# A change to a kernel

A Trainium2 kernel in raw Bass. Each change is traced through the code before it is run; then its result is given, and at the end why.

## The inputs

From the reference program:

~~~python
D_MODEL = 1024
BATCH = 1
SEQ = 256
DEPTH = 1
N_META = 16
DN_HEADS = 4
DN_HEAD_DIM = 128
DN_WIDTH = DN_HEADS * DN_HEAD_DIM
DN_CONV = 4
DN_CHUNK = 64
SB_HEADS = 8
SB_HEAD_DIM = 64
SB_WIDTH = SB_HEADS * SB_HEAD_DIM
SB_BLOCK = 128
N_BRANCH = 2
IN_COLS = 4 * DN_WIDTH + 2 * DN_HEADS + 3 * SB_WIDTH + N_BRANCH * D_MODEL
SPLIT_POINTS = [3 * DN_WIDTH, 4 * DN_WIDTH, 4 * DN_WIDTH + DN_HEADS, 4 * DN_WIDTH + 2 * DN_HEADS,
                4 * DN_WIDTH + 2 * DN_HEADS + 3 * SB_WIDTH]
COL_DN_V0 = 2 * DN_WIDTH
COL_SB_V0 = 4 * DN_WIDTH + 2 * DN_HEADS + 2 * SB_WIDTH
N_GROUPS = 4
EXPERTS_PER_GROUP = 8
TOP_K_IN_GROUP = 2
EXPERT_FF = 256
DEEPNORM_ALPHA = (2.0 * DEPTH) ** 0.25
DEEPNORM_BETA = (8.0 * DEPTH) ** -0.25
LN_EPS = 1e-5
RMS_EPS = 1e-6
DEPTH_2 = 2
N_MIXERS = 3
N_HEADS = 8
HEAD_DIM = D_MODEL // N_HEADS
ROT_DIM = HEAD_DIM // 4
ROPE_THETA = 500000.0
MOBA_BLOCK = 256
MOBA_TOPK = 3
Q_CHUNK = 16
POOL_WINDOWS = (2, 4, 8, 16)
CONV_WIDTH = 3
def setup_inputs(seed=0):
    out = dict(first_inputs(seed))
    for name, value in second_inputs(seed + 1).items():
        if name != "x":
            out[name + "_2"] = value
    return out
def setup_inputs(seed=0):
    import zlib
    import numpy as np
    out = dict(_drawn_inputs(seed))
    spreads = {}
    factors = {'b_gate': 8.0,
     'dn_norm_g': 7.009,
     'router_group_b': 8.0,
     'router_expert_b': 8.0,
     'norm_mix_2': 4.647,
     'norm_final_2': 22.976,
     'norm_mlp_2': 7.479,
     'pool_scale_2': 8.0}
    for name, (base, spread) in spreads.items():
        noise = np.random.default_rng([zlib.crc32(name.encode()), seed]).standard_normal(out[name].shape)
        drawn = base * np.exp(spread * noise) if base else spread * noise
        out[name] = __import__('jax').numpy.asarray(drawn.astype(out[name].dtype))
    for name, factor in factors.items():
        out[name] = (out[name] * factor).astype(out[name].dtype)
    return out
~~~

## The kernel

This version passes the check below. Parts that the changes do not touch are left out, as marked.

~~~python
import math
import numpy as np
import concourse.bass as bass
from concourse import mybir
F32 = mybir.dt.float32
F32R = mybir.dt.float32r
I32 = mybir.dt.int32
ALU = mybir.AluOpType
ACT = mybir.ActivationFunctionType
AX = mybir.AxisListType
P = 128
D = 1024
KD = D // P
SEQ = 256
NT = SEQ // P
META = 16
L = META + SEQ
# ... lines 18 to 28 left out
FF = 256
CAP = 32
QUADS = NG * NE * CAP // P
PAIR = 2 * P
SPILL = P
# ... lines 34 to 45 left out
SLOTS = 4
# ... lines 47 to 50 left out
UNIT = 4096
# ... lines 52 to 65 left out
    same = (r // 32 == q // 32) & (r % 32 < META) & (q % 32 < META)
# ... lines 67 to 92 left out
def build(nc, t):
    lay, const_w = const_layout()
    mm, tr = nc.tensor.matmul, nc.tensor.transpose
    act = nc.scalar.activation
    tt, ts, stt = nc.vector.tensor_tensor, nc.vector.tensor_scalar, nc.vector.scalar_tensor_tensor
    placed = {}
    def sb(name, shape, dt=F32):
        placed[name] = -(-nc.sbuf_base // 32) * 32
        return nc.alloc_sbuf_tensor(name, shape, dt)
    def parts(name, of, col, cols):
        return nc.alloc_sbuf_tensor_at(name, [P, cols], F32R, offset=placed[of] + 4 * col)[:, :]
    def f32(ap):
        return ap.bitcast(F32)
    named = {}
    def S(name):
        if name not in named:
            named[name] = nc.alloc_semaphore(name)
        return named[name]
# ... lines 111 to 117 left out
    B = [nc.alloc_psum_tensor(f"bank{i}", [P, 512], F32)[:, :] for i in range(8)]
    ring = sb("ring", [P, SLOTS, UNIT])
    cst = sb("cst", [P, const_w])
    params = sb("params", [P, 4, D])
    X0 = sb("X0", [P, NT, D])
    X1 = sb("X1", [P, 2 * NT, D])
    X2 = sb("X2", [P, NT * D])
    xT = sb("xT", [P, KD, L])
# ... lines 126 to 128 left out
    arena = sb("arena", [P, 19456])
    taken = {"arena": 0, "small": 0}
    def reg(cols):
        a = taken["arena"]
        taken["arena"] += cols
        assert taken["arena"] <= 19456, taken
        return arena[:, a:a + cols]
# ... lines 136 to 143 left out
    def cube(ap, c):
        return ap.rearrange("p (c i) -> p c i", c=c)
    HALF_U = UNIT // 2
    wlo = cube(parts("w_lo", "ring", 0, SLOTS * UNIT), SLOTS)
    xmeta = X2[0:META, 0:D]
    cwr = X2[:, D:D + P]
    first_hi = [parts("first_hi0", "params", 0, UNIT), parts("first_hi1", "arena", 14144, UNIT)]
    inTH, inTL = [cube(parts(n, "X1", a * KD * L, KD * L), KD) for a, n in enumerate(("in_hi", "in_lo"))]
    conv_out = cube(reg(12 * L), 12)
    sbT = cube(reg(8 * L), 8)
    sbv = cube(reg(3 * 512), 3)
    zs = cube(reg(NT * 512), NT)
    phase = taken["arena"]
    raw = cube(reg(12 * (L + 3)), 12)
    sq = cube(reg(8 * L), 8)
    taken["arena"] = phase
    AT, XI, XIT, TM, LM, LB, kdec, vb = [cube(reg(NM * P), NM) for _ in range(8)]
    QKT = cube(reg(8 * P), 8)
    kTm, vTm = reg(P), reg(P)
# ... lines 163 to 173 left out
    taken["arena"] = phase
    Z = reg(5120)
    SP = reg(5120)
    Z0, Z1, ZM = cube(Z[:, 0:2048], 8), cube(Z[:, 2048:3072], 8), cube(Z[0:META, 3072:5120], 8)
    SP0, SP1, SPM = cube(SP[:, 0:2048], 8), cube(SP[:, 2048:3072], 8), cube(SP[0:META, 3072:5120], 8)
    low_at = taken["arena"] - 5120
    SPL = parts("sp_lo", "arena", low_at, 3072)
    SPH = parts("sp_hi0", "arena", 12 * L, 2048), parts("sp_hi1", "arena", 0, 1024)
# ... lines 182 to 194 stand in the diff
    xs_spill = cube(reg(KD * SPILL), KD)
    ysb = X1[:, 2, :]
    hTs, sg, hid = X1[:, 3, 0:512], X1[:, 3, 512:512 + FF], X1[:, 3, 768:768 + FF]
    lg = cube(reg(2 * 36), 2)
    gl, exl = lg[:, :, 0:NG], lg[:, :, NG:36].rearrange("p t (g e) -> p t g e", g=NG)
    two = lambda: reg(2)
    mx, gs, gp, top1, top2, w1, w2, spill_rank, spill_w = [two() for _ in range(9)]
    gd, oh, g4 = [cube(reg(2 * NG), 2) for _ in range(3)]
    sl, sl2, oh1, oh2, e8, cmb, both = [cube(reg(2 * NE), 2) for _ in range(7)]
    picked, member, weight = [reg(2 * 32).rearrange("p (t g e) -> p t g e", t=2, g=NG) for _ in range(3)]
    outside, rank, tmp = [cube(reg(2 * 32), 2) for _ in range(3)]
    counts, over, pick = reg(32), reg(32), reg(32)
    n_over, c_max, flag_, lift, ovf = reg(1), reg(1), reg(1), reg(1), reg(2)
    assert taken["arena"] <= SPARE, taken
    ovi = sb("ovi", [P, 2], I32)
    taken["arena"] = 0
    qk = cube(reg(NT * 2 * D), NT)
    vv = cube(reg(NT * D), NT)
    qkT = cube(reg(16 * SEQ), 16)
    sc_ = cube(reg(AT_H * 3 * P), AT_H)
    pT = cube(reg(AT_H * 3 * P), AT_H)
    rope_t = [pT[:, 4:8, 0:256].rearrange("p (a h) d -> p a (h d)", a=4)[:, a, 0:256].rearrange("p (h d) -> p h d", h=16) for a in range(4)]
    bands = reg(12 * P).rearrange("p (g b t) -> p g b t", g=4, b=3)
    causal = reg(3 * P)
    taken["arena"] = 18852
    cosine, sine, ang, turn = [cube(reg(2 * HALF), 2) for _ in range(4)]
    posf = reg(2)
    posi = sb("posi", [P, 2], I32)
    mxs, sums = cube(arena[:, 18820:18836], 2), cube(arena[:, 18836:18852], 2)
    taken["arena"] = 0
    hidH, hidL = [parts(n, "arena", c, 2 * 4 * SEQ).rearrange("p (a c t) -> p a c t", a=2, c=4) for n, c in (("hidden_hi", 0), ("hidden_lo", 2048))]
    xTL = cube(parts("xT_lo", "X1", NT * D, KD * SEQ), KD)
    whi = cube(parts("w_hi", "arena", 6144, 2 * UNIT), 2)
    relu_t = cube(arena[:, 18304:18304 + 2 * 512], 2)
    turned_x = cube(arena[:, 14336:14336 + 2 * SEQ], 2)
    xTH = cube(parts("xT_hi", "xT", 0, KD * L), KD)
    gates = X1[:, :, :].rearrange("p (t b) d -> p t b d", t=NT)
# ... lines 232 to 234 left out
    by_feature = {n: vecs[:, 12 * CONV + i * KD:12 * CONV + (i + 1) * KD] for i, n in enumerate(VECTORS)}
# ... lines 236 to 248 left out
    ident = C("ident")
# ... lines 250 to 259 left out
    for i, (col, count) in enumerate([(0, 4), (512, 8), (1024, 12), (COL_SB, 16), (COL_SB + 512, 20), (COL_SB + 1024, 23),
                                      (COL_Z, 25)] + [(COL_G + 512 * i, 27 + 2 * i) for i in range(4)]):
        unit(wide(w_in, col), "proj", count)
    unit(wide(t["w_branch_dn"][0], 0, D, 4), "branch", 4)
    unit(wide(t["w_branch_sb"][0], 0, D, 4), "branch", 8)
    unit(wide(t["w_out"][0], 0), "mixed", 2)
    unit(wide(t["w_out"][0], 512), "mixed", 4)
    U_MOE = len(units)
    wg, wu, wd = t["expert_w_gate"][0], t["expert_w_up"][0], t["expert_w_down"][0]
    MOE_UNITS = 6 * QUADS
    MOE_SLOTS = 7
# ... lines 271 to 286 stand in the diff
        return 6 * q + (2 if s_ is None and q >= 2 else 0)
    def moe_loads(q, part):
        g, e0 = q // 2, 4 * (q % 2)
        if part < 4:
            return [(i * HALF_U, w[g, e0 + part].rearrange("(p k) n -> p (k n)", k=KD)) for i, w in enumerate((wg, wu))]
        return [(i * HALF_U, wd[g, e0 + 2 * (part - 4) + i].rearrange("(p k) n -> p (k n)", k=2)) for i in range(2)]
    def spill_loads(expert, part):
        pick_ = lambda w: w.rearrange("g e d n -> (g e) d n")[bass.ds(expert, 1)]
        if part == 0:
            return [(i * HALF_U, pick_(w).rearrange("a (p k) n -> p (a k n)", k=KD)) for i, w in enumerate((wg, wu))]
        half_ = pick_(wd).rearrange("a (p k) n -> p (a k n)", k=2)
        return [(i * D, half_[:, i * D:(i + 1) * D]) for i in range(2)]
    PASSES = SEQ // CAP
    def total(s_, main, per, c):
        return c if s_ is None else s_ * per + (main + c)
    def place(s_, q):
        return ORDER.index(q) if s_ is None else q
    def nth(s_, q):
        return total(s_, QUADS + 1, QUADS, place(s_, q) + 1)
    def up_count(s_, q):
        return total(s_, FIRST, MOE_UNITS, moe_unit(s_, q) + (4 if q < SPILLED else 1))
    def down_count(s_, q):
        return up_count(s_, q) + (2 if q < SPILLED else 1)
    def gather_index(s_, p, b):
        if s_ is not None:
            return 4 * p + b
        return b if p == 0 else 4 * p + 2 + b
    def pair_made(s_, p):
        return total(s_, 5, 4, p + 1 if s_ is not None or p == 0 else p + 2)
    U_TWO = len(units)
# ... lines 317 to 331 left out
    U_POOL = len(units)
# ... lines 333 to 369 left out
    def _(sp):
        def load(u, wait=True):
            if u >= SLOTS and wait:
                sp.wait_ge(S(freed[u - SLOTS][0]), freed[u - SLOTS][1])
            for a, k, src in units[u]:
                n = src.shape[2]
                sp.dma_start(slot(u)[:, a:a + k * n].rearrange("p (k n) -> p k n", k=k), src).then_inc(S(f"landed{u % SLOTS}"), 16)
        sp.dma_start(cst[:, 0:first_const], t["consts"][:, 0:first_const]).then_inc(S("cst_in"), 16)
        for i in range(NT):
            sp.dma_start(X0[:, i, :], t["x"][0, i * P:(i + 1) * P, :]).then_inc(S(f"x{i}_in"), 16)
        sp.dma_start(xmeta[:, :], t["meta_tokens"]).then_inc(S("meta_in"), 16)
        load(0)
        load(1)
        sp.dma_start(cst[:, first_const:], t["consts"][:, first_const:]).then_inc(S("squares_in"), 16)
        for u in range(2, U_TWO):
            load(u)
# ... lines 386 to 402 stand in the diff
        for j in FIRST_USE:
            moe_load(None, j, moe_loads(j // 6, j % 6))
        for q in ORDER:
            if q == SPILLED:
                sp.wait_ge(S("over_made"), 1)
# ... lines 408 to 414 stand in the diff
                for q in range(QUADS):
                    for part in range(6):
                        moe_load(s_, 6 * q + part, moe_loads(q, part))
            sp.wait_ge(S("moe_unit"), MOE_UNITS * PASSES + 2)
        for u in range(U_TWO, len(units)):
            if u < U_TWO + SLOTS:
                sp.wait_ge(S("moe_unit"), FIRST - 6 + (u - U_TWO))
            load(u, u >= U_TWO + SLOTS)
        for i in range(NT):
            sp.wait_ge(S("out_made"), 1 + i)
            sp.dma_start(t["out"][0, i * P:(i + 1) * P, :], X1[:, i, :]).then_inc(S("stored"), 16)
        sp.wait_ge(S("stored"), 16 * NT)
    @block.gpsimd
    def _(pool):
# ... lines 429 to 462 left out
        for what, name in ((SP, "sp_made"), (Z, "w_made")):
            pool.wait_ge(S(name), 1 if what is SP else 2)
# ... lines 465 to 470 left out
        pool.wait_ge(S("moe_unit"), FIRST)
# ... lines 472 to 478 left out
    def _(pe):
# ... lines 480 to 496 left out
        tr(B[2][:, 0:P], cwr[:, :], ident).then_inc(S("ba_psum"), 1)
# ... lines 498 to 589 left out
        for i, part in enumerate(PARTS):
# ... lines 591 to 595 left out
        for i, part in enumerate(PARTS):
# ... lines 597 to 616 left out
        tr(B[5][:, P:2 * P], vTm, ident).then_inc(S("chunk_psum"), 1)
# ... lines 618 to 805 left out
        for half in range(2):
            landed(pe, 13 + half)
            for i in range(NT):
                for k in range(KD):
                    if n == 0 and k % 2 == 0:
                        turned(0, k // 2)
                    last = mm(B[n], xT[:, k, i * P:(i + 1) * P], slab(13 + half, k), start=(k == 0), stop=(k == KD - 1))
                last.then_inc(S("mixed"), 1)
                n += 1
        keep_going(4)
        turn(X0, "xhat", 0, "four_psum")
# ... lines 817 to 823 left out
        def carry(i):
            for k in range(KD):
                mm(B[2 * i + k // 4][:, (k % 4) * P:(k % 4 + 1) * P], xs[:, k, i * P:(i + 1) * P], ident, start=(k % 4 == 0), stop=False)
# ... lines 827 to 831 left out
        of = lambda i: member[:, i].rearrange("p g e -> p (g e)")
        mm(B[4][:, 0:32], C("strict"), of(0), start=True, stop=True)
        mm(B[4][:, 32:64], C("strict"), of(1), start=True, stop=False)
        mm(B[4][:, 32:64], C("ones"), of(0), start=False, stop=True)
        mm(B[4][:, 64:96], C("ones"), of(0), start=True, stop=False)
        mm(B[4][:, 64:96], C("ones"), of(1), start=False, stop=True).then_inc(S("router_psum"), 1)
        def gathered(s_, n):
            name = "xs_act" if n % 2 == 0 else "xs_dve"
            pe.wait_ge(S(name), total(s_, 9, 8, n // 2 + 1))
        def gather(s_, p):
            pe.wait_ge(S("sel_made"), pair_made(s_, p))
            for b in range(4):
                if b == 3:
# ... lines 845 to 867 stand in the diff
                moe_landed(s_, j + e)
            w_ = [moe_slot(s_, j + e).rearrange("p (b k n) -> p b k n", b=2, k=KD) for e in range(4)]
            for k in range(KD):
                if q % 2 == 0 and k % 2 == 0:
                    gathered(s_, gather_index(s_, q // 2, k // 2))
                for e in range(4):
                    last = mm(cube(B[4][CAP * e:CAP * (e + 1), :], 2), xs[:, k, (q % 2) * P + CAP * e:(q % 2) * P + CAP * (e + 1)], w_[e][:, :, k, :], start=(k == 0), stop=(k == KD - 1))
                    if k == KD - 1:
                        last.then_inc(S("moe_unit"), 1)
        def up_spill():
            j = moe_unit(None, SPILLED)
            moe_landed(None, j)
            w_ = moe_slot(None, j).rearrange("p (b k n) -> p b k n", b=2, k=KD)
            gathered(None, 4)
            gathered(None, 5)
            for k in range(KD):
                last = mm(cube(B[4], 2), xs_spill[:, k, :], w_[:, :, k, :], start=(k == 0), stop=(k == KD - 1))
            last.then_inc(S("moe_unit"), 1)
        def turn_hidden(s_, q):
            pe.wait_ge(S("hid"), nth(s_, q))
            for k in range(2):
                tr(B[4][:, k * P:(k + 1) * P], hid[:, k * P:(k + 1) * P], ident)
            pe.wait_ge(S("sel_weighed"), 2 if q == SPILLED else pair_made(s_, q // 2))
            for i in range(NT):
                picks = selw_spill[:, i, :] if q == SPILLED else selw[:, i, (q % 2) * P:(q % 2 + 1) * P]
                last = tr(B[4][:, (2 + i) * P:(3 + i) * P], picks, ident)
            last.then_inc(S("hT_psum"), 1)
        def down_quad(s_, q):
            pe.wait_ge(S("hT_out"), nth(s_, q))
            j = moe_unit(s_, q) + 4
            for i in range(2):
                moe_landed(s_, j + i)
            w_ = [moe_slot(s_, j + e // 2)[:, (e % 2) * HALF_U:(e % 2 + 1) * HALF_U] for e in range(4)]
            for half in range(2):
                for k in range(2):
                    for e in range(4):
                        at = slice(CAP * e, CAP * (e + 1))
                        last = mm(B[6 + half][at, :], hTs[:, k * P + CAP * e:k * P + CAP * (e + 1)], w_[e][:, k * D + half * 512:k * D + (half + 1) * 512], start=(k == 0), stop=(k == 1))
            last.then_inc(S("moe_unit"), 2)
        def down_spill():
# ... lines 908 to 910 left out
            for half in range(2):
                for k in range(2):
                    last = mm(B[6 + half], hTs[:, k * P:(k + 1) * P], moe_slot(None, j)[:, k * D + half * 512:k * D + (half + 1) * 512], start=(k == 0), stop=(k == 1))
            last.then_inc(S("moe_unit"), 1)
# ... lines 915 to 917 left out
        def scatter(s_, q, first, final):
            y_copied(s_, q)
            for i in range(NT):
                for half in range(2):
                    last = mm(B[2 * i + half], hTs[:, (2 + i) * P:(3 + i) * P], ysb[:, half * 512:(half + 1) * 512], start=first, stop=final)
                    if final:
                        last.then_inc(S("scat"), 1)
        def experts(s_, order):
            gather(s_, 0)
            for n, q in enumerate(order):
# ... lines 928 to 937 left out
                if q == 0 and s_ is None:
# ... lines 939 to 941 left out
                if n and not last_one:
                    scatter(s_, order[n - 1], n == 1 and s_ is not None, False)
                turn_hidden(s_, q)
                if q == 0 and s_ is None:
# ... lines 946 to 949 left out
                    gathered(s_, gather_index(s_, q // 2 + 1, 2))
                if q == SPILLED:
                    down_spill()
# ... lines 953 to 959 stand in the diff
        flag = pe.value_load(ovi[0:1, 0:1], min_val=0, max_val=1)
        with pe.If(flag):
            pe.wait_ge(S("moe_out"), 8)
            with pe.Fori(0, PASSES - 1) as s_:
# ... lines 964 to 970 stand in the diff
            for u in range(6):
                w_hi, w_lo = whi[:, u % 2, :], wlo[:, (U_TWO + u) % SLOTS, :]
                pe.wait_ge(S("split_hi"), SPLIT0 + 2 * u + 2)
                for i in range(NT):
# ... lines 975 to 978 left out
                    for k in range(KD):
                        if u == 0 and k % 2 == 0:
                            pe.wait_ge(S("xT_split"), k // 2 + 1)
                        for i_ in (range(NT) if u == 0 else (i,)):
                            for x_ in (xTH, xTL):
                                mm(B[(2 * u + i_) % 4], x_[:, k, i_ * P:(i_ + 1) * P], w_hi[:, k * 512:(k + 1) * 512], start=(k == 0 and x_ is xTH), stop=False)
# ... lines 985 to 998 left out
            for g in range(8):
# ... lines 1000 to 1003 left out
                for j in range(2):
                    for i in range(NT):
                        last = tr(B[4 + g % 4][:, (2 * j + i) * P:(2 * j + i + 1) * P], qk[:, i, (2 * g + j) * P:(2 * g + j + 1) * P], ident)
# ... lines 1007 to 1092 left out
        def from_first(c):
            at, x_ = (c % 2) * SEQ, X1[:, 0, c * P:(c + 1) * P]
# ... lines 1095 to 1116 left out
    def _(sc):
        line = Line(sc, "act_line")
        def four_copies(call):
            for b in (0, 2):
                sc.wait_ge(S("four_psum"), 4 * call + b + 1)
                act(xT[:, 2 * b:2 * b + 2, 0:SEQ], cube(B[4 + b], 2), ACT.Copy).then_inc(S("turned_act"), 1)
# ... lines 1123 to 1139 left out
        for k in range(0, KD, 2):
            sc.wait_ge(S("xT_psum"), k + 1)
            act(xT[:, k, :], B[4 + k % 4][:, 0:L], ACT.Identity, scale=by_feature["emb_g"][:, k:k + 1], bias=by_feature["emb_b"][:, k:k + 1]).then_inc(S("xT_act"), 1)
        def first_split(u):
# ... lines 1144 to 1146 left out
            for i in range(2):
                half = slice(i * HALF_U, (i + 1) * HALF_U)
                act(first_hi[u % 2][:, half], slot(u)[:, half], ACT.Copy).then_inc(S("split_hi"), 1)
        sc.wait_ge(S("xT_act"), 4)
        sc.wait_ge(S("xT_dve"), 4)
        act(flat(inTH), flat(xT), ACT.Copy).then_inc(S("xT_act"), 1)
# ... lines 1153 to 1155 left out
        for c in range(N_DN):
            sc.wait_ge(S("proj"), c + 1)
            act(raw[:, c, 3:3 + L], B[c % 4][:, 0:L], ACT.Copy).then_inc(S("proj_out"), 1)
# ... lines 1159 to 1173 left out
        for c in range(8):
            sc.wait_ge(S("proj"), N_DN + c + 1)
            act(sbT[:, c, :], B[(N_DN + c) % 4][:, 0:L], ACT.Copy, scale=(SB_D ** -0.5 if c < 4 else 1.0)).then_inc(S("proj_out"), 1)
# ... lines 1177 to 1188 left out
        for i, part in enumerate(PARTS):
# ... lines 1190 to 1202 left out
        act(vb[:, 8, :], B[5][:, P:2 * P], ACT.Copy, scale=BE[:, 8:9]).then_inc(S("chunk_act"), 1)
# ... lines 1204 to 1210 left out
        act(vnew[:, 0, :], B[0][:, 0:P], ACT.Copy).then_inc(S("v_out"), 1)
# ... lines 1212 to 1215 left out
        for i in range(NT):
# ... lines 1217 to 1222 left out
            act(flat(vnew), B[1], ACT.Copy).then_inc(S("v_out"), 1)
        for g in range(4):
            sc.wait_ge(S("z_psum"), g + 7)
            act(ZM[:, 2 * g:2 * g + 2, :], cube(B[(7, 0, 1, 2)[g]][0:META, :], 2), ACT.Copy).then_inc(S("zm_out"), 1)
# ... lines 1227 to 1235 left out
        for f, kw in ((ACT.Abs, {}), (ACT.Exp, {"scale": -1.0}), (ACT.Ln, {"bias": None})):
            src, srm = (Z[:, 0:3072], Z[0:META, 3072:5120]) if f is ACT.Abs else (SP[:, 0:3072], SP[0:META, 3072:5120])
# ... lines 1238 to 1240 left out
            if f is ACT.Ln:
# ... lines 1242 to 1244 left out
        for n in range(8):
# ... lines 1246 to 1249 left out
            if n in (3, 4):
                sc.wait_ge(S("masked"), 2)
                half = n - 3
                act(SPH[half], SP[:, 2048 * half:2048 + 1024 * half], ACT.Copy).then_inc(S("sp_ln"), 1)
        for i in range(NT):
            sc.wait_ge(S("mix_psum"), i + 1)
            act(odT[:, :, i * P:(i + 1) * P], cube(B[6 + i], 4), ACT.Copy).then_inc(S("branch_in"), 1)
# ... lines 1257 to 1261 left out
        act(Z[0:META, 3072:5120], Z[0:META, 3072:5120], ACT.Exp).then_inc(S("w_made"), 1)
        for i in range(NT):
            sc.wait_ge(S("mix_psum"), i + 3)
            act(osT[:, 2 * i:2 * i + 2, :], cube(B[6 + i], 2), ACT.Copy).then_inc(S("branch_in"), 1)
# ... lines 1266 to 1281 stand in the diff
        act(w2, w2, ACT.Exp).then_inc(S("router_act"), 1)
        def gathered(s_, n, dst, bk, k0):
            sc.wait_ge(S("xs_psum"), total(s_, 18, 16, n + 1))
            for j in range(dst.shape[1]):
# ... lines 1286 to 1291 left out
        def quad(s_, q):
            sc.wait_ge(S("moe_unit"), up_count(s_, q))
# ... lines 1294 to 1296 left out
            if q == 0 and s_ is None:
# ... lines 1298 to 1301 left out
            act(hTs, B[4], ACT.Copy).then_inc(S("hT_out"), 1)
            sc.wait_ge(S("moe_unit"), down_count(s_, q))
            act(ysb[:, 0:512], B[6], ACT.Copy).then_inc(S("y_act"), 1)
        def experts(s_, order):
            gather(s_, 0)
            for q in order:
                quad(s_, q)
                if s_ is None and q == 3:
# ... lines 1310 to 1318 left out
        def hi_halves(u, n):
            for i in range(2):
                half = slice(i * HALF_U, (i + 1) * HALF_U)
                act(whi[:, n % 2, half], slot(u)[:, half], ACT.Copy).then_inc(S("split_hi"), 1)
# ... lines 1323 to 1341 left out
        def deviation2(r, i, ready, count):
            line(mean_square(r, i, ready, count))
            act(std2[:, 2 * r + i:2 * r + i + 1], sq2[:, 2 * r + i:2 * r + i + 1], ACT.Sqrt, scale=1.0 / D, bias=C("eps6")).then_inc(S("std2"), 1)
# ... lines 1345 to 1352 left out
        for n in range(12):
# ... lines 1354 to 1356 left out
            act(dst, B[n % 4], ACT.Copy, scale=inv2[:, i:i + 1]).then_inc(S("qkv_out"), 1)
            if i == 1 and u < 4:
                qkv_hi(u + 2)
        for g in range(0, 8, 2):
            sc.wait_ge(S("att_psum"), g + 1)
            act(flat(qkT[:, 2 * g:2 * g + 2, :]), B[4 + g % 4], ACT.Copy).then_inc(S("qkT_act"), 1)
# ... lines 1363 to 1415 left out
    def _(dve):
        line = Line(dve, "dve_line")
        def four_copies(call):
            for b in (1, 3):
                dve.wait_ge(S("four_psum"), 4 * call + b + 1)
                nc.vector.tensor_copy(xT[:, 2 * b:2 * b + 2, 0:SEQ], cube(B[4 + b], 2)).then_inc(S("turned_dve"), 1)
# ... lines 1422 to 1455 left out
        for k in range(1, KD, 2):
            dve.wait_ge(S("xT_psum"), k + 1)
            ts(xT[:, k, :], B[4 + k % 4][:, 0:L], by_feature["emb_g"][:, k:k + 1], by_feature["emb_b"][:, k:k + 1], ALU.mult, ALU.add).then_inc(S("xT_dve"), 1)
        def first_low(u):
            for i in range(2):
                half = slice(i * HALF_U, (i + 1) * HALF_U)
                dve.wait_ge(S("split_hi"), 2 * u - 1 + i)
                tt(wlo[:, u % SLOTS, half], slot(u)[:, half], f32(first_hi[u % 2][:, half]), ALU.subtract).then_inc(S("split_lo"), 1)
        dve.wait_ge(S("xT_act"), 5)
        dve.wait_ge(S("xT_dve"), 4)
        tt(flat(inTL), flat(xT), f32(flat(inTH)), ALU.subtract).then_inc(S("xT_dve"), 1)
# ... lines 1467 to 1511 left out
        tt(KF, DL, DEC, ALU.subtract).then_inc(S("dec_out"), 1)
        rowbank = (B[4], B[6], B[7])
        for i, part in enumerate(PARTS):
# ... lines 1515 to 1520 left out
        for i, part in enumerate(PARTS):
# ... lines 1522 to 1533 left out
        ts(kdec[:, 8, :], B[5][:, 0:P], KF[:, 8:9], None, ALU.mult).then_inc(S("chunk_dve"), 1)
        dve.wait_ge(S("lb_made"), 3)
        for i, part in enumerate(PARTS):
# ... lines 1537 to 1548 left out
        for lv in range(INNER):
# ... lines 1550 to 1553 left out
            for i, part in enumerate(level_parts(lv)):
# ... lines 1555 to 1561 left out
                tt(XITc[:, part, :], XITc[:, part, :] if lv else halves("eye2", n), cube(XAX_BANK[i][:, 0:n * HW], n), ALU.subtract).then_inc(S("inv_step"), 1)
# ... lines 1563 to 1566 left out
        for i in range(NT):
            dve.wait_ge(S("inv_xax"), inverse_count(INNER, i))
            ts(XIT[upper_, PARTS[i], lower_], cube(XAX_BANK[i][upper_, 0:4 * HW], 4), -1.0, None, ALU.mult).then_inc(S("inv_step"), 1)
# ... lines 1570 to 1600 left out
        def gate(n):
# ... lines 1602 to 1604 left out
            tt(gates[:, i, u // 2, cols], B[(GATE0 + n) % 4 if n else 6], params[:, 2 + u // 2, cols], ALU.add).then_inc(S("gate_out"), 1)
# ... lines 1606 to 1614 left out
        for n in range(2, 8):
            gate(n)
            if n in (4, 6):
# ... lines 1618 to 1621 left out
                tt(SPL[:, at], SP[:, at], f32(SPH[half]), ALU.subtract).then_inc(S("sp_made"), 1)
            if n in (3, 5):
# ... lines 1624 to 1626 left out
                tt(X0[:, i, :], X0[:, i, :], params[:, 1, :], ALU.add).then_inc(S("stream_made"), 1)
        for g in range(4):
            hs = slice(2 * g, 2 * g + 2)
            dve.wait_ge(S("later_psum"), g + 1)
            tt(Z0[:, hs, :], Z0[:, hs, :], cube(B[g], 2), ALU.subtract).then_inc(S("later_out"), 1)
        for g in range(2):
            dve.wait_ge(S("later_psum"), g + 5)
            hs = slice(4 * g, 4 * g + 4)
            tt(Z1[:, hs, :], Z1[:, hs, :], cube(B[4 + g], 4), ALU.subtract).then_inc(S("later_out"), 1)
        for g in range(4):
            hs = slice(2 * g, 2 * g + 2)
            dve.wait_ge(S("later_psum"), g + 7)
            tt(ZM[:, hs, :], ZM[:, hs, :], cube(B[(6, 7, 4, 5)[g]][0:META, :], 2), ALU.subtract).then_inc(S("later_out"), 1)
# ... lines 1640 to 1650 left out
        for n in range(4):
            half, i = n // 2, n % 2
            x = X0[:, i, half * 512:(half + 1) * 512]
            dve.wait_ge(S("mixed"), n + 1)
# ... lines 1655 to 1663 left out
        for i in range(NT):
            hat(X0[:, i, :], X0[:, i, :], 1 + i).then_inc(S("xhat"), 1)
        for b in (1, 3):
            dve.wait_ge(S("four_psum"), 4 + b + 1)
# ... lines 1668 to 1678 stand in the diff
            last = tt(lg[:, i, :], B[i][:, 0:36], rbias, ALU.add)
        last.then_inc(S("router_dve"), 1)
        dve.wait_ge(S("router_dve"), 1)
        line(red(mx, gl, AX.X, ALU.max))
        line(tt(gd, gl, b3(mx, NG), ALU.subtract))
# ... lines 1684 to 1696 left out
            line(tt(one_hot, e8, b3(gs, NE), ALU.is_equal))
        largest(sl, top1, oh1)
        line(stt(sl2, oh1, NEG, sl, ALU.mult, ALU.add))
        largest(sl2, top2, oh2)
# ... lines 1701 to 1707 stand in the diff
        line(ts(outside, member.rearrange("p t g e -> p t (g e)"), -1024.0, 1024.0, ALU.mult, ALU.add))
        dve.wait_ge(S("router_psum"), 2)
        line(tt(rank, cube(B[4][:, 0:64], 2), outside, ALU.add))
        line(nc.vector.tensor_copy(counts, B[4][:, 64:96]))
        def select(p):
            for i in range(NT):
                slots = C("iota")[:, 0:CAP].unsqueeze(1).broadcast_to([P, 8, CAP])
                last = tt(cube(sel[:, i, :], 8), slots, rank[:, i, 8 * p:8 * p + 8].unsqueeze(2).broadcast_to([P, 8, CAP]), ALU.is_equal)
            last.then_inc(S("sel_made"), 1)
        def weigh(s_, p):
# ... lines 1718 to 1724 stand in the diff
            dve.wait_ge(S("xs_psum"), total(s_, 18, 16, n + 1))
            for j in range(dst.shape[1]):
                k, w = k0 + j, dst.shape[2]
                last = ts(dst[:, j, :], bk[:, j * w:(j + 1) * w], slot_g[:, k:k + 1], slot_b[:, k:k + 1], ALU.mult, ALU.add)
# ... lines 1729 to 1733 left out
        line(ts(over, counts, float(CAP), None, ALU.is_gt))
        line(red(n_over, over, AX.X, ALU.add))
        line(red(c_max, counts, AX.X, ALU.max))
        line(ts(flag_, c_max, float(CAP + SPILL), None, ALU.is_gt))
# ... lines 1738 to 1740 left out
        line(ts(ovf[:, 1:2], n_over, float(NG * NE - 1), None, ALU.min))
        nc.vector.tensor_copy(ovi[:, :], ovf).then_inc(S("over_made"), 1)
        line(ts(lift, ovf[:, 0:1], 4096.0, -float(CAP), ALU.mult, ALU.add))
        line(tt(tmp, rank, over.unsqueeze(1).broadcast_to([P, 2, 32]), ALU.mult))
        line(red(spill_rank, tmp, AX.X, ALU.add))
        line(ts(spill_rank, spill_rank, lift, None, ALU.add))
        for i in range(NT):
            last = ts(sel_spill[:, i, :], C("iota"), spill_rank[:, i:i + 1], None, ALU.is_equal)
# ... lines 1749 to 1753 left out
        line(ts(w1, w2, 1.0, None, ALU.add))
# ... lines 1755 to 1760 left out
        spread(weight, cmb).then_inc(S("weighed"), 1)
        dve.wait_ge(S("weighed"), 1)
        line(tt(tmp, weight.rearrange("p t g e -> p t (g e)"), over.unsqueeze(1).broadcast_to([P, 2, 32]), ALU.mult))
        weigh(None, 0)
# ... lines 1765 to 1771 stand in the diff
            by_k = lambda a: a.rearrange("s (p k) -> s k p", k=2)
            tt(cube(hid, 2), by_k(sg), by_k(B[4][:, FF:2 * FF]), ALU.mult).then_inc(S("hid"), 1)
            if q == 0 and s_ is None:
                gathered(None, 5, xs_spill[:, 4:8, :], B[7], 4)
            if q % 2 and q < QUADS - 1:
                gather(s_, q // 2 + 1)
            dve.wait_ge(S("moe_unit"), down_count(s_, q))
            nc.vector.tensor_copy(ysb[:, 512:1024], B[7]).then_inc(S("y_dve"), 1)
            if q < QUADS - 2 and q % 2 == 0:
                select(q // 2 + 1)
            elif q < QUADS - 1 and q % 2:
                weigh(s_, q // 2 + 1)
        def part_of(x, n):
            return x[:, n // 2, (n % 2) * 512:(n % 2 + 1) * 512]
        def statistics(count):
            for n in range(4):
                dve.wait_ge(S("scat"), count + n + 1)
                nc.vector.bn_stats(stats[:, 1 + n // 2, n % 2, :], B[n]).then_inc(S("moe_out"), 1)
# ... lines 1790 to 1796 stand in the diff
            for i in range(NT):
                last = ts(ang[:, i, :], C("freq"), posf[:, i:i + 1], None, ALU.mult)
            line(last)
            for out, quarter in ((sine, 0.0), (cosine, 0.25)):
                line(ts(turn, ang, 1.0 / (2 * math.pi), quarter, ALU.mult, ALU.add))
                line(ts(turn, turn, ROUND, -ROUND, ALU.add, ALU.add))
# ... lines 1803 to 1805 left out
                if quarter:
                    line(ts(out, out, math.pi / 2, None, ALU.add))
                line(ts(out, out, 3.1415925, -3.1415925, ALU.min, ALU.max))
# ... lines 1809 to 1815 left out
                angles()
                tt(scale2, by_feature["ln2_g"], by_feature["mix0"], ALU.mult)
                tt(shift2, by_feature["ln2_b"], by_feature["mix0"], ALU.mult).then_inc(S("affine2"), 1)
        statistics(0)
# ... lines 1820 to 1826 stand in the diff
                dve.wait_ge(S("next_ranks"), s_ + 1)
                select(0)
                weigh(s_, 0)
                gather(s_, 0)
# ... lines 1831 to 1834 left out
            dve.wait_ge(S("moe_out"), 4 * PASSES + 8)
        dve.wait_ge(S("moe_out"), 4)
# ... lines 1837 to 1840 left out
        for n in range(4):
            ins = hat(part_of(X1, n), B[n], 1 + n // 2)
            if n % 2:
                ins.then_inc(S("xhat"), 1)
        def turned_lo(call, scale, shift=None):
            for k in range(KD):
# ... lines 1847 to 1849 left out
                if shift is None:
                    last = stt(xTL[:, k, :], src, scale[:, k:k + 1], f32(xTH[:, k, 0:SEQ]), ALU.mult, ALU.subtract)
                else:
                    line(ts(turned_x[:, k % 2, :], src, scale[:, k:k + 1], shift[:, k:k + 1], ALU.mult, ALU.add))
                    last = tt(xTL[:, k, :], turned_x[:, k % 2, :], f32(xTH[:, k, 0:SEQ]), ALU.subtract)
                if k % 2:
                    last.then_inc(S("xT_split"), 1)
        def lo_halves(u, n, hi_count):
            for i in range(2):
                half = slice(i * HALF_U, (i + 1) * HALF_U)
                dve.wait_ge(S("split_hi"), SPLIT0 + hi_count + (i + 1))
                tt(wlo[:, u % SLOTS, half], slot(u)[:, half], f32(whi[:, n % 2, half]), ALU.subtract).then_inc(S("split_lo"), 1)
        turned_lo(0, scale2, shift2)
        lo_halves(U_TWO, 0, 0)
        dve.wait_ge(S("params23_in"), 48)
        for i in range(NT):
            line(tt(X0[:, i, :], X1[:, i, :], params[:, 2, :], ALU.mult))
            tt(X0[:, i, :], X0[:, i, :], params[:, 3, :], ALU.add).then_inc(S("stream_made"), 1)
# ... lines 1868 to 1889 left out
        for h in range(AT_H):
# ... lines 1891 to 1893 left out
            ts(mxs[:, :, h], mxs[:, :, h], -AT_D ** -0.5, None, ALU.mult).then_inc(S("max_made"), 1)
# ... lines 1895 to 1917 left out
        def mlp(m):
            turned_lo(1 + m, by_feature[f"mlp{m}"])
            def square(j, jj=0, wait=True):
                for pr in range(2):
# ... lines 1922 to 1931 left out
                    tt(hidL[:, j % 2, hs, :], r_, f32(hidH[:, j % 2, hs, :]), ALU.subtract).then_inc(S("squared"), 1)
# ... lines 1933 to 1947 left out
            if m == 0:
                dve.wait_ge(S("params01_in"), 64)
                landed(dve, U_POOL)
                w_ = slot(U_POOL)[:, 0:KD * FF].rearrange("p (g k n) -> p g k n", g=4, k=2)
# ... lines 1952 to 1964 left out
        for i in range(NT):
            dve.wait_ge(S("std2"), 3 + i)
            inverse_rms(3 + i, slice(4 + i, 5 + i))
            ts(X1[:, i, :], X0[:, i, :], inv2[:, 4 + i:5 + i], None, ALU.mult).then_inc(S("pool_in"), 1)
# ... lines 1969 to 1981 left out
        for i in range(NT):
            dve.wait_ge(S("std2"), 5 + i)
            inverse_rms(5 + i, slice(8 + i, 9 + i))
            stt(X1[:, i, :], X0[:, i, :], inv2[:, 8 + i:9 + i], params[:, 1, :], ALU.mult, ALU.mult).then_inc(S("out_made"), 1)
# ... lines 1986 to 2004 left out
~~~

## The check

Each version is built for the chip and then run in the instruction-level simulator with its race detector on. The run must end, and the outputs must be finite and agree with the reference within bounds. A version can fail by a data race, a semaphore race, a deadlock, NaN or inf, wrong values, a read of memory that it has not written, or a refusal by the build. The simulator fills memory that was never written with NaN and refuses most reads of bytes that still belong to an earlier tile. The race detector takes semaphore waits and drains, with what follows from them, as order. Queue order serves between TensorE's matmuls and transposes, except in the row-tile case below; on another engine it does not order a compute instruction's write after an earlier compute instruction's read, whatever the distance. It also counts as data races, when nothing orders them, two engines on one PSUM bank and 32-partition quadrant, reads included; two matmuls from different row tiles of one tiling mode into one bank and quadrant; and two Pool instructions in which different Q7 cores both read or both write the same 16 partitions, the cores being counted from each operand's start partition. A wait on an engine's compute instruction covers its earlier compute instructions. Most reads of SBUF or PSUM bytes last written under another tensor's name are refused, padding included.

## Change 1, to the kernel above

~~~diff
--- before.py
+++ after.py
@@ -182,13 +182,10 @@
     SP0s, SP1s = (cube(SPH[0], 8), cube(SPL[:, 0:2048], 8)), (cube(SPH[1], 8), cube(SPL[:, 2048:3072], 8))
     lower_r, ones_r = [parts(f"{n}_r", "X2", P * i, P) for i, n in enumerate(("lower", "ones"))]
     wr, rbias = cube(arena[:, 18496:18496 + KD * 36], KD), arena[:, 18784:18820]
-    hiX = parts("h1_hi", "X1", 0, NT * D).rearrange("p (i k c) -> p i k c", i=NT, k=KD)
-    loX = parts("h1_lo", "xT", 0, NT * D).rearrange("p (i k c) -> p i k c", i=NT, k=KD)
+    xhatT = X0[:, :, :].rearrange("p i (c k) -> p i k c", k=KD)
     taken["arena"] = 0
-    sel = cube(parts("select", "arena", 0, NT * PAIR), NT)
-    reg(NT * PAIR)
-    sel_spill = cube(parts("select_spill", "arena", taken["arena"], NT * SPILL), NT)
-    reg(NT * SPILL)
+    sel = cube(reg(NT * PAIR), NT)
+    sel_spill = cube(reg(NT * SPILL), NT)
     selw = cube(reg(NT * PAIR), NT)
     selw_spill = cube(reg(NT * SPILL), NT)
     xs = cube(reg(KD * PAIR), KD)
@@ -271,16 +268,18 @@
     FIRST = MOE_UNITS + 2
     SPILLED = QUADS
     ORDER = [0, 1, SPILLED] + list(range(2, QUADS))
-    once = (params[:, :, :].rearrange("p a d -> p (a d)"), nc.alloc_sbuf_tensor_at("X1_X2", [P, UNIT], F32, offset=placed["X1"] + 4 * NT * D)[:, :])
+    ONCE = 3
+    assert placed["xT"] == placed["X2"] + 4 * NT * D == placed["X1"] + 4 * 3 * NT * D
+    once = [params[:, :, :].rearrange("p a d -> p (a d)"), X1[:, :, :].rearrange("p a d -> p (a d)"), nc.alloc_sbuf_tensor_at("X2_xT", [P, UNIT], F32, offset=placed["X2"])[:, :]]
     spare = [arena[:, SPARE + a * UNIT:SPARE + (a + 1) * UNIT] for a in range(3)]
-    FIRST_USE = [0, 5, 6, 7, 8, 2, 1, 3, 4]
+    FIRST_USE = [0, 5, 6, 7, 8, 9, 1, 3, 2, 4]
     def moe_at(s_, j):
         if s_ is None:
-            return MOE_SLOTS + j if j < 2 else (j - 2) % MOE_SLOTS
+            return MOE_SLOTS + j if j < ONCE else (j - ONCE) % MOE_SLOTS
         return j % MOE_SLOTS
     def moe_slot(s_, j):
         m = moe_at(s_, j)
-        return once[m - MOE_SLOTS] if m >= MOE_SLOTS else spare[m - 3] if 3 <= m < 6 else ring[:, {6: 3}.get(m, m), :]
+        return once[m - MOE_SLOTS] if m >= MOE_SLOTS else spare[m - 2] if 2 <= m < 5 else ring[:, (m + 1) % MOE_SLOTS if m < 2 else 3 * (6 - m), :]
     def moe_unit(s_, q):
         if s_ is None and q == SPILLED:
             return 12
@@ -386,17 +385,19 @@
         def moe_load(s_, j, loads):
             if s_ is not None:
                 sp.wait_ge(S("moe_unit"), total(s_, FIRST, MOE_UNITS, max(0, j - MOE_SLOTS + 1)))
-            elif j >= MOE_SLOTS + 2:
+            elif j >= MOE_SLOTS + ONCE:
                 sp.wait_ge(S("moe_unit"), j - MOE_SLOTS + 1)
             elif j == 0:
                 sp.wait_ge(S("gate_out"), 8)
                 sp.wait_ge(S("stream_made"), 2)
             elif j == 1:
                 sp.wait_ge(S("four_psum"), 4)
+            elif j == 2:
+                sp.wait_ge(S("mixed"), 4)
             elif j in (5, 6, 7):
                 sp.wait_ge(S("mix_psum"), 4)
             else:
-                of = U_TWO - 4 + (8, 2, 3, 4).index(j)
+                of = U_TWO - 4 + (8, 9, 3, 4).index(j)
                 sp.wait_ge(S(freed[of][0]), freed[of][1])
             for a, src in loads:
                 sp.dma_start(moe_slot(s_, j)[:, a:a + src.shape[1]], src).then_inc(S(f"moe_in{moe_at(s_, j)}"), 16)
@@ -408,7 +409,7 @@
                 flag = sp.value_load(ovi[0:1, 0:1], min_val=0, max_val=1)
                 expert = sp.value_load(ovi[0:1, 1:2], min_val=0, max_val=NG * NE - 1)
             for part in range(6 if q < SPILLED else 2):
-                if moe_unit(None, q) + part > MOE_SLOTS + 1:
+                if moe_unit(None, q) + part >= MOE_SLOTS + ONCE:
                     moe_load(None, moe_unit(None, q) + part, moe_loads(q, part) if q < SPILLED else spill_loads(expert, part))
         with sp.If(flag):
             with sp.Fori(0, PASSES - 1) as s_:
@@ -845,23 +846,21 @@
                     gathered(s_, gather_index(s_, p, 0))
                 for kk in range(2):
                     for i in range(NT):
-                        for m, x_ in enumerate((hiX, loX)):
-                            last = mm(B[(5, 6, 7, 5)[b]][:, kk * PAIR:(kk + 1) * PAIR], x_[:, i, 2 * b + kk, :], sel[:, i, :], start=(i == 0 and m == 0), stop=(i == NT - 1 and m == 1))
+                        last = mm(B[(5, 6, 7, 5)[b]][:, kk * PAIR:(kk + 1) * PAIR], xhatT[:, i, 2 * b + kk, :], sel[:, i, :], start=(i == 0), stop=(i == NT - 1))
                 last.then_inc(S("xs_psum"), 1)
         def gather_spill():
             pe.wait_ge(S("sel_made"), 2)
             for n in range(2):
                 for c in range(4):
                     for i in range(NT):
-                        for m, x_ in enumerate((hiX, loX)):
-                            last = mm(B[6 + n][:, c * P:(c + 1) * P], x_[:, i, 4 * n + c, :], sel_spill[:, i, :], start=(i == 0 and m == 0), stop=(i == NT - 1 and m == 1))
+                        last = mm(B[6 + n][:, c * P:(c + 1) * P], xhatT[:, i, 4 * n + c, :], sel_spill[:, i, :], start=(i == 0), stop=(i == NT - 1))
                 last.then_inc(S("xs_psum"), 1)
         def moe_landed(s_, j):
             m = moe_at(s_, j)
             if m >= MOE_SLOTS:
                 return pe.wait_ge(S(f"moe_in{m}"), 32)
-            main, per = 32 * len(range(m + 2, FIRST, MOE_SLOTS)), 32 * len(range(m, MOE_UNITS, MOE_SLOTS))
-            pe.wait_ge(S(f"moe_in{m}"), total(s_, main, per, 32 * ((j - (2 if s_ is None else 0)) // MOE_SLOTS + 1)))
+            main, per = 32 * len(range(m + ONCE, FIRST, MOE_SLOTS)), 32 * len(range(m, MOE_UNITS, MOE_SLOTS))
+            pe.wait_ge(S(f"moe_in{m}"), total(s_, main, per, 32 * ((j - (ONCE if s_ is None else 0)) // MOE_SLOTS + 1)))
         def up_quad(s_, q):
             j = moe_unit(s_, q)
             for e in range(4):
@@ -953,7 +952,6 @@
                 else:
                     down_quad(s_, q)
             scatter(s_, order[-1], False, True)
-        pe.wait_ge(S("h1_low"), 2)
         keep_going(1)
         experts(None, ORDER)
         pe.wait_ge(S("over_made"), 1)
@@ -964,7 +962,7 @@
                 experts(s_, range(QUADS))
             pe.wait_ge(S("moe_out"), 4 * PASSES + 4)
             for n in range(4):
-                mm(B[n], ident, X0[:, n // 2, (n % 2) * 512:(n % 2 + 1) * 512], start=True, stop=True).then_inc(S("scat"), 1)
+                mm(B[n], ident, X1[:, n // 2, (n % 2) * 512:(n % 2 + 1) * 512], start=True, stop=True).then_inc(S("scat"), 1)
         def attention():
             keep_going(4)
             turn(X1, "xhat", 2, "xT_turned")
@@ -1266,16 +1264,11 @@
         four_copies(0)
         warm_sqrt()
         deviation(5, slice(1, 3))
-        def rounded(i):
-            sc.wait_ge(S("xhat"), i + 1)
-            act(hiX[:, i], X0[:, i, :].rearrange("q (p k) -> q k p", k=KD), ACT.Copy).then_inc(S("h1_round"), 1)
-        rounded(0)
         for b in (0, 2):
             sc.wait_ge(S("four_psum"), 4 + b + 1)
             for k in (2 * b, 2 * b + 1):
                 last = act(xs[:, k, :], B[4 + b][:, (k % 2) * SEQ:(k % 2 + 1) * SEQ], ACT.Identity, scale=by_feature["ln1_g"][:, k:k + 1], bias=by_feature["ln1_b"][:, k:k + 1])
             last.then_inc(S("turned_act"), 1)
-        rounded(1)
         sc.wait_ge(S("router_dve"), 2)
         act(gd, gd, ACT.Exp).then_inc(S("router_act"), 1)
         sc.wait_ge(S("router_dve"), 4)
@@ -1668,11 +1661,6 @@
             for k in (2 * b, 2 * b + 1):
                 last = ts(xs[:, k, :], B[4 + b][:, (k % 2) * SEQ:(k % 2 + 1) * SEQ], by_feature["ln1_g"][:, k:k + 1], by_feature["ln1_b"][:, k:k + 1], ALU.mult, ALU.add)
             last.then_inc(S("turned_dve"), 1)
-        def low_part(i):
-            dve.wait_ge(S("xhat"), i + 1)
-            dve.wait_ge(S("h1_round"), i + 1)
-            tt(loX[:, i], X0[:, i, :].rearrange("q (p k) -> q k p", k=KD), f32(hiX[:, i]), ALU.subtract).then_inc(S("h1_low"), 1)
-        low_part(0)
         dve.wait_ge(S("router_in"), 16 * (NG + 5))
         dve.wait_ge(S("router_psum"), 1)
         for i in range(NT):
@@ -1701,7 +1689,6 @@
         line(tt(both, oh1, oh2, ALU.add))
         spread = lambda out, vals: [tt(out[:, i], oh[:, i, :].unsqueeze(2).broadcast_to([P, NG, NE]), vals[:, i, :].unsqueeze(1).broadcast_to([P, NG, NE]), ALU.mult) for i in range(NT)][-1]
         spread(member, both).then_inc(S("router_dve"), 1)
-        low_part(1)
         line(tt(w2, top2, top1, ALU.subtract))
         dve.nop().then_inc(S("router_dve"), 1)
         dve.wait_ge(S("router_dve"), 3)
@@ -1718,7 +1705,7 @@
             dve.wait_ge(S("sel_made"), pair_made(s_, p))
             for i in range(NT):
                 w_ = weight[:, i].rearrange("p g e -> p (g e)")[:, 8 * p:8 * p + 8].unsqueeze(2).broadcast_to([P, 8, CAP])
-                last = tt(cube(selw[:, i, :], 8), cube(f32(sel[:, i, :]), 8), w_, ALU.mult)
+                last = tt(cube(selw[:, i, :], 8), cube(sel[:, i, :], 8), w_, ALU.mult)
             last.then_inc(S("sel_weighed"), 1)
         select(0)
         def gathered(s_, n, dst, bk, k0):
@@ -1765,7 +1752,7 @@
         red(spill_w, tmp, AX.X, ALU.add).then_inc(S("weighed"), 1)
         dve.wait_ge(S("weighed"), 2)
         for i in range(NT):
-            last = ts(selw_spill[:, i, :], f32(sel_spill[:, i, :]), spill_w[:, i:i + 1], None, ALU.mult)
+            last = ts(selw_spill[:, i, :], sel_spill[:, i, :], spill_w[:, i:i + 1], None, ALU.mult)
         last.then_inc(S("sel_weighed"), 1)
         def quad(s_, q):
             dve.wait_ge(S("sg_made"), nth(s_, q))
@@ -1790,7 +1777,7 @@
         def collect(s_):
             for n in range(4):
                 dve.wait_ge(S("scat"), total(s_, 4, 4, n + 1))
-                tt(part_of(X0, n), part_of(X0, n), B[n], ALU.add).then_inc(S("moe_out"), 1)
+                tt(part_of(X1, n), part_of(X1, n), B[n], ALU.add).then_inc(S("moe_out"), 1)
         def angles():
             dve.wait_ge(S("pos_in"), 32)
             line(nc.vector.tensor_copy(posf, posi[:, :]))
@@ -1820,7 +1807,7 @@
         with dve.If(flag):
             dve.wait_ge(S("moe_out"), 4)
             for n in range(4):
-                nc.vector.tensor_copy(part_of(X0, n), B[n]).then_inc(S("moe_out"), 1)
+                nc.vector.tensor_copy(part_of(X1, n), B[n]).then_inc(S("moe_out"), 1)
             dve.wait_ge(S("moe_out"), 8)
             with dve.Fori(0, PASSES - 1) as s_:
                 ts(rank, rank, -float(CAP), None, ALU.add).then_inc(S("next_ranks"), 1)
~~~

### Trace

1. Hunks in order.
 - Views: `hiX`/`loX` (F32R, over X1 and xT) go; `xhatT` views X0; `sel`, `sel_spill` become plain F32 arena regions.
 - Slots: `ONCE = 3`; `once` is params, all of X1, and a new tensor `X2_xT`; new `FIRST_USE`, `moe_at`, `moe_slot`.
 - `moe_load`: waits for j=2, 9 and the threshold. SP loop: skip threshold.
 - PE: `gather`, `gather_spill` use one fp32 product; `moe_landed` counts follow ONCE; the `h1_low` wait goes; the final identity products read X1.
 - ACT: `rounded` goes. DVE: `low_part` goes, `f32()` is dropped in `weigh` and `selw_spill`, `collect` and the overflow copies go to X1.

2. View and operands. `xhatT[p,i,k,c]` is X0[p, i, 8c+k], the permutation the removed `rearrange("q (p k) -> q k p", k=KD)` used. The stationary operand is 128 columns at step 8, fp32; partitions come from dim 0. The moving operand is `sel[:, i, :]`, 256 fp32 columns, and both are F32. Two kk halves of 256 columns fill one 2 KiB bank. Each group now has two products, start at i=0 and stop at i=1, and the kk=0 group closes before kk=1 starts, so a `first_mm` clear hurts no open group (the Trainium skill's PSUM page: it clears bits, not data). The value is at least as exact as the hi/lo sum.

3. Arena. `sel` takes 512 columns, `sel_spill` 256, `selw` 512, `selw_spill` 256, as before; `xs` still begins at column 1536. `select` writes `sel` under the name arena, and `weigh` reads it under that name.

4. Slot map. j=0,1,2 give m=7,8,9; j=3..9 give m=0..6. `moe_slot`: m=0 is ring 1, m=1 ring 2, m=2..4 spare 0..2, m=5 ring 3·1=3, m=6 ring 0. There are 11+2+2=15 units before U_TWO, so the last four (11,12,13,14) sit in ring 3,0,1,2. `(8, 9, 3, 4).index(j)` pairs j=8 with unit 11 (ring 3), 9 with 12 (ring 0), 3 with 13 (ring 1), 4 with 14 (ring 2). Each wait guards the right slot. j=5,6,7 land in spare 0..2 under `mix_psum` 4, as before.

5. Reload. j=10 goes to m=0, last used by j=3; it waits `moe_unit` ≥ 10-7+1 = 4, which q=0's up work supplies. A middle trip: j=24 is m=0, previous j=17, wait 18. The last: j=49 is m=4, previous j=42, wait 43. `FIRST_USE` holds ten distinct values 0..9, and the loop loads from 10 on, so nothing is missed or loaded twice.

6. Landed counts. For the main pass, 32·((j-3)//7+1): j=3 gives 32, j=10 gives 64. `range(m + ONCE, 50, 7)` counts the main loads of m; m=0 has j=3,10,...,45, seven. In the later passes `s_*per + main + 32*(j//7+1)` continues it. m=7..9 wait for 32 once, two DMAs of 16 each.

7. Does the second layer take ring slots too early? Units 15..18 go to ring 3,0,1,2 and wait 44,45,46,47. Last uses: j=43 (m=5, ring 3), 44 (m=6, ring 0), 45 (ring 1), 46 (ring 2). The thresholds match exactly, since `moe_unit` n means units 0..n-1 are consumed.

8. X2_xT bounds. X1 is 4096 columns, X2 2048, xT 8·272=2176, allocated one after another; X2+8192 bytes is xT, and X1+24576 bytes is xT, so the assert holds. The slot's 4096 columns cover X2 and the first 2048 of xT.

9. Is xT still read when j=2 lands? `mixed` reaches 4 on the last product of the last xT loop; PE completes in order, so all of that loop's reads are done. The second `four_psum` round writes `xs`, not xT, and `loX` is gone. X2 was already handed to the weights at `four_psum` 4, which is earlier. Closed.

10. Is X1 free at `four_psum` 4? X1[:, 2:4] was overwritten at that point before. X1[:, 0:2] is new there: it holds the first token tile's gates. The code that mixes the branches is left out; `four_psum` 4 ends the transposes of the mixed stream, which needs all gates. The printed residual code uses `X0`. No printed line reads X1[:, 0:2] between there and the experts.

11. X1 also contains `ysb`, `hTs`, `sg`, `hid`, while j=1 fills all of it. Could ACT overwrite the weights? `quad` waits `moe_unit` ≥ `up_count(None,0)` = 0+4 before writing `sg`; the fourth increment follows all four experts' last products. `hid` follows `sg_made`, `hTs` follows that, and `ysb` waits `down_count` = 6. Ordered.

12. X0 must now live through all gathers. Printed writers after `xhat`: formerly the overflow copy and `collect`, both moved to X1[:, 0:2]; the later `X0` = X1·params+params comes after DVE's `scat` waits, behind every gather on PE. X1[:, 0:2] has no other user in the overflow passes, since m never exceeds 6 there. `moe_out`: 4 statistics + 4 copies + 28 = 36 = 4·8+4, so PE reads X1 after the last sum; statistics 4 more give 40 = 4·PASSES+8. The rewriting of X1 by `hat` follows `scat`.

13. Waits removed. PE's `h1_low` 2 made X0 parts ready; now `turn(X0, "xhat", ...)` has already waited for `xhat`, and `gather` waits `sel_made` 1. Banks 5, 6 and 7 were last read by the `four_psum` copies into `xs`; the router products that consume all of `xs` need those copies, though their wait lines are left out. DVE reads B[4] for `rank` and `counts` inside `line`, before `sel_made`, so the up work on B[4] is later. ACT's `xhat` wait is implied by `four_psum` 5.

14. its wait covers the earlier instruction, so the nop's increment to `router_dve` 4 cannot run ahead. `low_part(0)` leaves no dependent behind; the next instructions wait `router_in` and `router_psum`.

15. SP order 0,5,6,7,8,9,1,3,2,4: the waits are gates, mix, branch 4, branch 8, four_psum 4, mixed 2, mixed 4, mixed 4. Those events precede the experts and need no later load, so no cycle forms.

16. Forecast: no fault was found. The riskiest new access is the j=1 DMA over X1[:, 0:2] where gates stood; `sp.wait_ge(S("four_psum"), 4)` closes it as far as the printed lines show. The remaining doubt is in scratch use in omitted lines. It should pass.

Verdict before the run: it passes the check (chance of passing: 85 in 100).

### Result

The version passed the check.

## Why change 1 passed

A near version failed with a data race:

~~~text
RaceCondition: Single-core race (core 0)
WRITE(ring) without proper synchronization with prior op WRITE(ring) that updates landed1 to 112, but this WRITE only waited on landed1 >= 96. Both are SDMA packets (numbered per (queue, engine) ring, over the whole run, in the order their producers registered them): prior is packets on HWDGE queue of SP (qSPDynamicHW) engines 0,1,2,3,4,5,6,7,8,9,10,11,12,13,14,15 (#31 on engine 0); current is packets on HWDGE queue of SP (qSPDynamicHW) engines 0,1,2,3,4,5,6,7,8,9,10,11,12,13,14,15 (#45 on engine 0): same ring (engine 0), but no packet from #31 up to (not including) #45 carries DMB or WB, and  [cut]
[cut]
~~~

From that version to this one:

~~~diff
--- before.py
+++ after.py
@@ -280,5 +280,5 @@
     def moe_slot(s_, j):
         m = moe_at(s_, j)
-        return once[m - MOE_SLOTS] if m >= MOE_SLOTS else spare[m - 2] if 2 <= m < 5 else ring[:, (m + 1) % MOE_SLOTS if m < 2 else m - 5 + 3 * (m == 5), :]
+        return once[m - MOE_SLOTS] if m >= MOE_SLOTS else spare[m - 2] if 2 <= m < 5 else ring[:, (m + 1) % MOE_SLOTS if m < 2 else 3 * (6 - m), :]
     def moe_unit(s_, q):
         if s_ is None and q == SPILLED:
~~~

The easiest place to break is the table from logical slot to ring slot. Here `3 * (6 - m)` sends m=5 to ring 3 and m=6 to ring 0; m=0 and m=1 take rings 1 and 2. The guard `(8, 9, 3, 4).index(j)` pairs j=9, which is m=6, with unit 12, the last tenant of ring 0 (12 % 4 = 0). Each ring slot is thus refilled only after its own reader is done.

In the near version `m - 5 + 3 * (m == 5)` gives 3 for m=5 but 1 for m=6, so j=9 lands in ring 1, beside m=0, still guarded by unit 12's release. Unit 13 loads ring 1 (13 % 4 = 1) and counts on `landed1`. The message shows a ring write that had waited for `landed1 >= 96` against a write that takes it to 112: likely j=9's load against unit 13's.

The message finds no barrier between the packets on the one SP queue. The Trainium skill's DMA page gives the rule: sharing a queue does not order the writes of two DMAs, and a wait on the first's full completion before the second is issued does. The guard must therefore follow the physical slot.

On a chip. No chip run of this version is shown, and a pass in the simulator leaves that open.

The trace in hindsight. The forecast was right. Step 4 decided it: it evaluates `moe_slot` for m=5 and m=6 and matches each ring slot to the unit that its wait releases, the very relation the near version breaks. Steps 5 to 7 recount correctly: j=10 waits 4, j=49 waits 43, units 15 to 18 wait 44 to 47. Step 10 rests on left-out lines for the readers of the gates in `X1[:, 0:2]`, and step 13 on left-out router waits. The pass settles both for the simulator, and with them the life of X0 through the main pass's gathers in step 12.

To carry over. When a change renumbers the slots of a weight ring, evaluate the index formula for every logical slot, check that no two share a physical slot, and check that each load's wait names the last reader of that physical slot.
